# Replacing PE transposes by 32×32 VectorE block transposes (V through a DRAM scratch, cached K and spatial weights pre-blocked by DMA), and deeper weight prefetch

A Trainium2 kernel in Tile, reviewed for correctness before it was run.

## The reference

~~~python
import jax, jax.numpy as jnp
from jax import lax
import numpy as np
D_MODEL = 1024
BATCH = 1
SEQ = 256
DEPTH = 2
DEC_BATCH = 1
DEC_SEQ = 32
PAST_LEN = 256
CHUNK = 64
N_EVEN = (DEPTH + 1) // 2
N_ODD = DEPTH // 2
EPS = 1e-6
FFN_SCALE = 0.5
D_FF = 2816
H_A = 8
DK_A = D_MODEL // H_A
DV_A = D_MODEL // H_A
HGRN_BLOCK = 16
H_B = 8
DH_B = D_MODEL // H_B
Q_BLOCK = 128
GMLP_LEN = 128
D_C = 2 * D_MODEL
G_C = 8
DG_C = D_C // G_C
EVEN_SIZES = (H_A * DK_A, H_A * DK_A, H_A * DV_A, H_A * DV_A, H_B * DH_B, H_B * DH_B, H_B * DH_B)
D_IN_EVEN = 2 * H_A * DK_A + 2 * H_A * DV_A + 3 * H_B * DH_B
D_MIX_EVEN = H_A * DV_A + H_B * DH_B
kernel_name = 'hybrid_hgrn2_stickbreak_gmlp_stream_step'
def _split_points(sizes):
    pts, acc = [], 0
    for s in sizes[:-1]:
        acc += s
        pts.append(acc)
    return pts
def _rms(x, g):
    xf = x.astype(jnp.float32)
    y = xf * lax.rsqrt(jnp.mean(jnp.square(xf), axis=-1, keepdims=True) + EPS)
    return (y * g.astype(jnp.float32)).astype(x.dtype)
def _layernorm(x, g, b):
    xf = x.astype(jnp.float32)
    xc = xf - jnp.mean(xf, axis=-1, keepdims=True)
    y = xc * lax.rsqrt(jnp.mean(jnp.square(xc), axis=-1, keepdims=True) + EPS)
    return (y * g.astype(jnp.float32) + b.astype(jnp.float32)).astype(x.dtype)
def _swiglu(x, w_gate, w_up, w_down):
    return (jax.nn.silu(x @ w_gate) * (x @ w_up)) @ w_down
def _hgrn_lower_bounds(lb_param):
    p = jax.nn.softmax(lb_param.astype(jnp.float32), axis=0)
    return jnp.cumsum(p, axis=0)[:-1]
def _hgrn2(q, k, v, log_f, s0):
    B, T, H, _ = q.shape
    L = HGRN_BLOCK
    n_blk = -(-T // L)
    pad = n_blk * L - T
    def prep(a):
        a = jnp.pad(a, ((0, 0), (0, pad), (0, 0), (0, 0)))
        return jnp.moveaxis(a.reshape(B, n_blk, L, H, a.shape[-1]), 1, 0)
    causal = jnp.tril(jnp.ones((L, L), dtype=bool))
    def step(S, blk):
        qb, kb, vb, lfb = blk
        c = jnp.cumsum(lfb, axis=1)
        diff = c[:, :, None] - c[:, None, :]
        decay = jnp.exp(jnp.where(causal[None, :, :, None, None], diff, -jnp.inf))
        scores = jnp.einsum('bthc,btshc,bshc->bhts', qb, decay, kb)
        o = jnp.einsum('bhts,bshd->bthd', scores, vb) + jnp.einsum('bthc,bhcd->bthd', qb * jnp.exp(c), S)
        c_last = c[:, -1]
        k_dec = kb * jnp.exp(c_last[:, None] - c)
        S_new = jnp.exp(c_last)[..., None] * S + jnp.einsum('bshc,bshd->bhcd', k_dec, vb)
        return S_new, o
    S_fin, o = lax.scan(step, s0, (prep(q), prep(k), prep(v), prep(log_f)))
    o = jnp.moveaxis(o, 0, 1).reshape(B, n_blk * L, H, v.shape[-1])[:, :T]
    return o, S_fin
def _stick_breaking(q, q_pos, k, v, k_pos):
    z = jnp.einsum('bqhd,bkhd->bhqk', q, k, preferred_element_type=jnp.float32) * (DH_B ** -0.5)
    mask = (k_pos[None, :] < q_pos[:, None])[None, None]
    log_stay = jnp.where(mask, jax.nn.log_sigmoid(-z), 0.0)
    log_pass = lax.cumsum(log_stay, axis=3, reverse=True) - log_stay
    w = jnp.where(mask, jnp.exp(jax.nn.log_sigmoid(z) + log_pass), 0.0)
    return jnp.einsum('bhqk,bkhd->bqhd', w.astype(v.dtype), v, preferred_element_type=jnp.float32)
def _mixer_ab(h, w_in, lb, g_out, g_q, g_k, w_out, s0, k_past, v_past):
    B, T, _ = h.shape
    f32 = jnp.float32
    qa, fa, va, ga, qb, kb, vb = jnp.split(h @ w_in, _split_points(EVEN_SIZES), axis=-1)
    heads_a = lambda a: a.reshape(B, T, H_A, -1)
    f = lb + (1.0 - lb) * jax.nn.sigmoid(fa.astype(f32))
    if s0 is None:
        s0 = jnp.zeros((B, H_A, DK_A, DV_A), f32)
    o_a, s_new = _hgrn2(heads_a(jax.nn.silu(qa).astype(f32)), heads_a(1.0 - f),
                        heads_a(va.astype(f32)), heads_a(jnp.log(f)), s0.astype(f32))
    o_a = _rms(o_a, g_out) * jax.nn.sigmoid(heads_a(ga.astype(f32)))
    qb = _rms(qb.reshape(B, T, H_B, DH_B), g_q)
    kb = _rms(kb.reshape(B, T, H_B, DH_B), g_k)
    vb = vb.reshape(B, T, H_B, DH_B)
    if k_past is None:
        nq = T // Q_BLOCK
        q_blocks = jnp.moveaxis(qb.reshape(B, nq, Q_BLOCK, H_B, DH_B), 1, 0)
        q_pos = jnp.arange(T).reshape(nq, Q_BLOCK)
        k_pos = jnp.arange(T)
        o_b = lax.map(lambda a: _stick_breaking(a[0], a[1], kb, vb, k_pos), (q_blocks, q_pos))
        o_b = jnp.moveaxis(o_b, 0, 1).reshape(B, T, H_B, DH_B)
    else:
        P = k_past.shape[1]
        k_all = jnp.concatenate([k_past.astype(kb.dtype), kb], axis=1)
        v_all = jnp.concatenate([v_past.astype(vb.dtype), vb], axis=1)
        o_b = _stick_breaking(qb, P + jnp.arange(T), k_all, v_all, jnp.arange(P + T))
    mix = jnp.concatenate([o_a.reshape(B, T, -1).astype(h.dtype), o_b.reshape(B, T, -1).astype(h.dtype)], axis=-1)
    return mix @ w_out, s_new.astype(h.dtype), kb, vb
def _mixer_c(h, w_in, ln_g, ln_b, w_s, b_s, w_out):
    B, T, _ = h.shape
    u, v = jnp.split(jax.nn.gelu(h @ w_in), 2, axis=-1)
    v = _layernorm(v, ln_g, ln_b)
    L = min(T, GMLP_LEN)
    n = T // L
    pos = jnp.arange(L)
    mask = (pos[None, :] // CHUNK) <= (pos[:, None] // CHUNK)
    ws = jnp.where(mask[None], w_s[:, :L, :L], 0.0).astype(v.dtype)
    vg = v.reshape(B, n, L, G_C, DG_C)
    mixed = jnp.einsum('gij,bnjgc->bnigc', ws, vg) + b_s[:, :L].T[None, None, :, :, None].astype(v.dtype)
    return (u * mixed.reshape(B, T, D_C)) @ w_out, v
def _trunk(x, p, hgrn_state, sb_k, sb_v):
    lbs = _hgrn_lower_bounds(p['ab_lb'])
    new_k, new_v, new_s, new_cv = [], [], [], []
    for l in range(DEPTH):
        x = x + FFN_SCALE * _swiglu(_rms(x, p['ffn1_norm'][l]), p['ffn1_w_gate'][l], p['ffn1_w_up'][l], p['ffn1_w_down'][l])
        h = _rms(x, p['mix_norm'][l])
        if l % 2 == 0:
            e = l // 2
            y, s, k, v = _mixer_ab(h, p['ab_w_in'][e], lbs[e], p['ab_g_out'][e], p['ab_g_q'][e], p['ab_g_k'][e],
                                   p['ab_w_out'][e],
                                   None if hgrn_state is None else hgrn_state[e],
                                   None if sb_k is None else sb_k[e],
                                   None if sb_v is None else sb_v[e])
            new_s.append(s)
            new_k.append(k)
            new_v.append(v)
        else:
            o = l // 2
            y, cv = _mixer_c(h, p['c_w_in'][o], p['c_ln_g'][o], p['c_ln_b'][o], p['c_w_s'][o], p['c_b_s'][o], p['c_w_out'][o])
            new_cv.append(cv)
        x = x + y
        x = x + FFN_SCALE * _swiglu(_rms(x, p['ffn2_norm'][l]), p['ffn2_w_gate'][l], p['ffn2_w_up'][l], p['ffn2_w_down'][l])
    return x, new_k, new_v, new_s, new_cv
def setup_inputs(seed: int = 0) -> dict:
    key = jax.random.key(seed)
    ks = iter(jax.random.split(key, 40))
    nrm = lambda shape, scale: jax.random.normal(next(ks), shape, jnp.float32) * scale
    gain = lambda shape: 1.0 + nrm(shape, 0.02)
    return {
        'x_prompt': nrm((BATCH, SEQ, D_MODEL), 1.0),
        'x_sample': nrm((DEC_BATCH, DEC_SEQ, D_MODEL), 1.0),
        'cache_sb_k': nrm((N_EVEN, DEC_BATCH, PAST_LEN, H_B, DH_B), 1.0),
        'cache_sb_v': nrm((N_EVEN, DEC_BATCH, PAST_LEN, H_B, DH_B), 1.0),
        'state_hgrn': nrm((N_EVEN, DEC_BATCH, H_A, DK_A, DV_A), 0.5),
        'ffn1_norm': gain((DEPTH, D_MODEL)),
        'ffn1_w_gate': nrm((DEPTH, D_MODEL, D_FF), D_MODEL ** -0.5),
        'ffn1_w_up': nrm((DEPTH, D_MODEL, D_FF), D_MODEL ** -0.5),
        'ffn1_w_down': nrm((DEPTH, D_FF, D_MODEL), D_FF ** -0.5),
        'mix_norm': gain((DEPTH, D_MODEL)),
        'ffn2_norm': gain((DEPTH, D_MODEL)),
        'ffn2_w_gate': nrm((DEPTH, D_MODEL, D_FF), D_MODEL ** -0.5),
        'ffn2_w_up': nrm((DEPTH, D_MODEL, D_FF), D_MODEL ** -0.5),
        'ffn2_w_down': nrm((DEPTH, D_FF, D_MODEL), D_FF ** -0.5),
        'ab_w_in': nrm((N_EVEN, D_MODEL, D_IN_EVEN), D_MODEL ** -0.5),
        'ab_lb': nrm((N_EVEN + 1, H_A * DK_A), 0.1),
        'ab_g_out': gain((N_EVEN, H_A, DV_A)),
        'ab_g_q': gain((N_EVEN, DH_B)),
        'ab_g_k': gain((N_EVEN, DH_B)),
        'ab_w_out': nrm((N_EVEN, D_MIX_EVEN, D_MODEL), D_MIX_EVEN ** -0.5),
        'c_w_in': nrm((N_ODD, D_MODEL, 2 * D_C), D_MODEL ** -0.5),
        'c_ln_g': gain((N_ODD, D_C)),
        'c_ln_b': nrm((N_ODD, D_C), 0.02),
        'c_w_s': nrm((N_ODD, G_C, GMLP_LEN, GMLP_LEN), GMLP_LEN ** -0.5),
        'c_b_s': 1.0 + nrm((N_ODD, G_C, GMLP_LEN), 0.1),
        'c_w_out': nrm((N_ODD, D_C, D_MODEL), D_C ** -0.5),
    }
def reference(x_prompt, x_sample, cache_sb_k, cache_sb_v, state_hgrn, ffn1_norm, ffn1_w_gate, ffn1_w_up,
              ffn1_w_down, mix_norm, ffn2_norm, ffn2_w_gate, ffn2_w_up, ffn2_w_down, ab_w_in, ab_lb, ab_g_out,
              ab_g_q, ab_g_k, ab_w_out, c_w_in, c_ln_g, c_ln_b, c_w_s, c_b_s, c_w_out):
    p = {'ffn1_norm': ffn1_norm, 'ffn1_w_gate': ffn1_w_gate, 'ffn1_w_up': ffn1_w_up, 'ffn1_w_down': ffn1_w_down,
         'mix_norm': mix_norm, 'ffn2_norm': ffn2_norm, 'ffn2_w_gate': ffn2_w_gate, 'ffn2_w_up': ffn2_w_up,
         'ffn2_w_down': ffn2_w_down, 'ab_w_in': ab_w_in, 'ab_lb': ab_lb, 'ab_g_out': ab_g_out, 'ab_g_q': ab_g_q,
         'ab_g_k': ab_g_k, 'ab_w_out': ab_w_out, 'c_w_in': c_w_in, 'c_ln_g': c_ln_g, 'c_ln_b': c_ln_b,
         'c_w_s': c_w_s, 'c_b_s': c_b_s, 'c_w_out': c_w_out}
    y_prompt, pk, pv, ps, _ = _trunk(x_prompt, p, None, None, None)
    y_sample, sk, sv, ss, scv = _trunk(x_sample, p, state_hgrn, cache_sb_k, cache_sb_v)
    return (y_prompt, y_sample, jnp.stack(pk), jnp.stack(pv), jnp.stack(ps),
            jnp.stack(sk), jnp.stack(sv), jnp.stack(ss), jnp.stack(scv))
_first_inputs = setup_inputs
def setup_inputs(seed=0):
    import zlib
    import numpy as np
    out = dict(_first_inputs(seed))
    spreads = {}
    factors = {'ffn1_norm': 4.249,
     'ffn2_norm': 5.954,
     'ab_g_out': 30.338,
     'ab_g_q': 200.0,
     'ab_g_k': 26.93,
     'c_ln_g': 21.231,
     'c_ln_b': 21.378,
     'c_b_s': 8.0,
     'cache_sb_k': 4.27,
     'cache_sb_v': 3.061}
    for name, (base, spread) in spreads.items():
        noise = np.random.default_rng([zlib.crc32(name.encode()), seed]).standard_normal(out[name].shape)
        drawn = base * np.exp(spread * noise) if base else spread * noise
        out[name] = __import__('jax').numpy.asarray(drawn.astype(out[name].dtype))
    for name, factor in factors.items():
        out[name] = (out[name] * factor).astype(out[name].dtype)
    return out
_narrow_inputs = setup_inputs
def setup_inputs(seed=0):
    out = dict(_narrow_inputs(seed))
    wider = {'ab_g_q': 5.04, 'ab_g_k': 3.37, 'c_ln_g': 3.16, 'c_ln_b': 3.16}
    for name, times in wider.items():
        mean = out[name].mean()
        out[name] = (mean + times * (out[name] - mean)).astype(out[name].dtype)
    return out
_drawn_inputs = setup_inputs
def setup_inputs(seed=0):
    import zlib
    import numpy as np
    out = dict(_drawn_inputs(seed))
    spreads = {}
    factors = {}
    for name, (base, spread) in spreads.items():
        noise = np.random.default_rng([zlib.crc32(name.encode()), seed]).standard_normal(out[name].shape)
        drawn = base * np.exp(spread * noise) if base else spread * noise
        out[name] = __import__('jax').numpy.asarray(drawn.astype(out[name].dtype))
    for name, factor in factors.items():
        out[name] = (out[name] * factor).astype(out[name].dtype)
    return out
~~~

## The kernel before

This version passed the check below.

Parts that the change does not touch are left out, as marked.

~~~python
from contextlib import ExitStack
import numpy as np
import concourse.bass as bass
from concourse import mybir
F32 = mybir.dt.float32
F32R = mybir.dt.float32r
U8 = mybir.dt.uint8
AF = mybir.ActivationFunctionType
ALU = mybir.AluOpType
PSUM = bass.MemoryType.PSUM
P = 128
D = 1024
KD = D // P
TP = 256
TS = 32
NT = TP + TS
DFF = 2816
KF = DFF // P
PAST = 256
DC = 2048
EPS = 1e-6
HB = 8
LEVELS = (1, 2, 4, 8, 16, 32, 64)
NM = 5
NS = 3
WIN = ((32, 160), (160, 288), (0, 128))
S2 = 2 * TS
N2 = 2 * NT
B1, B2 = slice(S2, S2 + TP), slice(S2 + TP, N2)
def col(w, b):
    a = S2 + TP * w + P * b
    return slice(a, a + P)
ROWS = (P, P, TS)
def shape_constants():
    ident = np.eye(P, dtype=np.float32)
    s = np.arange(P)[:, None]
    t = np.arange(P)[None, :]
    ge = (s <= t).astype(np.float32)
    gep = np.concatenate([ge, np.zeros((P, P), np.float32), ge], 1)
    smp = np.zeros((P, PAST + TS), np.float32)
    smp[:64, PAST:] = np.tile(ge[:TS, :TS], (2, 1))
    lts = np.zeros((P, TS), np.float32)
    lts[:64] = np.tile(1 - ge[:TS, :TS], (2, 1))
    cf = np.concatenate([ident, ident, ident[::-1], gep, smp, lts], 1)
    lv = np.zeros((P, NM, 2, P), np.float32)
    ls = np.zeros((2, 2, TS, NS, 2, TS), np.float32)
    for i, m in enumerate(LEVELS[:NM]):
# ... lines 48 to 51 left out
        for h in range(2):
            ls[i % 2, h, :, i // 2, h].reshape(TS, -1, 2, m)[:, :, 1] = b[:TS, :TS // 2].reshape(TS, -1, m)
    return np.ascontiguousarray(cf), np.concatenate([lv.reshape(P, -1), ls.reshape(P, -1)], 1)
class Lane:
    def __init__(self, rate):
# ... lines 57 to 67 left out
            self.credit = 1.0
            self.go(0)
class Net:
    PIECE = 2
    NORM_RATE = 0.17
    RATES = (0.65, 0.55)
    def __init__(self, tc, ctx, I, O):
        self.tc, self.nc, self.I, self.O = tc, tc.nc, I, O
        e = ctx.enter_context
        self.const = e(tc.tile_pool(name="const", bufs=1))
        self.wraw = e(tc.tile_pool(name="wraw", bufs=3))
        self.wspl = e(tc.tile_pool(name="wspl", bufs=4))
        self.acc = e(tc.tile_pool(name="acc", bufs=2, space=PSUM))
        self.misc = e(tc.tile_pool(name="misc", bufs=4, space=PSUM))
        self.nrm = e(tc.tile_pool(name="nrm", bufs=1))
        self.stream, self.pos = [], 0
        self.raw, self.spl = {}, {}
        self.uid = 0
        self.ahead = None
        self.lanes = []
        self.lv = None
        self.nlane = Lane(self.NORM_RATE)
    def t(self, pool, shape, tag, dt=F32, bufs=None):
        self.uid += 1
        kw = {} if bufs is None else {"bufs": bufs}
        return pool.tile(shape, dt, tag=tag, name=f"{tag}_{self.uid}", **kw)
    def ps(self, name):
        self.uid += 1
        return self.misc.tile([P, 512], F32, tag="ps", name=f"{name}_{self.uid}")
    def pair_ps(self):
        self.uid += 1
        return self.acc.tile([P, 2, 512], F32, tag="acc", name=f"acc_{self.uid}")
    def power(self, x, n):
        r = self.t(self.nrm, [P, 8], "pw", bufs=4)
        self.nc.gpsimd.tensor_tensor(out=r[:, :n], in0=x, in1=self.mhalf[:, :n], op=ALU.pow)
        return r
    def to_tok(self, x, b, name, s=None):
        pv = self.ps(name)
        for w in range(2):
            self.nc.tensor.transpose(pv[:, w * P:w * P + P], x[:, col(w, b)], self.ident)
        if b == 0:
            self.nc.tensor.transpose(pv[:, TP:TP + P], x[:, 0:P] if s is None else s, self.ident)
        return pv
    def windows(self, x, b, name):
        pv = self.ps(name)
        for i, (s, e) in enumerate(WIN):
            self.nc.tensor.transpose(pv[:, i * P:i * P + P], x[:, b, s:e], self.ident)
        return pv
    def to_cols(self, name, b, x, xs):
        pt = self.ps(name)
        for i in range(2):
            self.nc.tensor.transpose(pt[:, i * P:i * P + P], x[:, i], self.ident)
        if b == 0:
            self.nc.tensor.transpose(pt[:, TP:TP + P], xs, self.ident)
        return pt
    def both(self, x):
        return x.rearrange("p h (n t) -> p (h n) t", t=TS)[:, 0:2 * P // TS:P // TS + 1]
    def add_chunk(self, *aps):
        self.stream.append(aps)
    def blocks(self, i):
        return sum(a.shape[0] for a in self.stream[i]) // P if i < len(self.stream) else 0
    def fetch(self, i):
        if i >= len(self.stream) or i in self.raw:
            return
        w = self.t(self.wraw, [P, 8, 256], "wraw")
        k = 0
        for ap in self.stream[i]:
            n = ap.shape[0] // P
            self.nc.sync.dma_start(out=w[:, k:k + n], in_=ap.rearrange("(k p) c -> p k c", p=P))
            k += n
        self.raw[i] = w
    def fetch_part(self, j):
# ... lines 140 to 142 left out
        ap, = self.stream[0]
        self.nc.sync.dma_start(out=self.raw[0][:, n * j:n * j + n],
                               in_=ap[n * j * P:n * (j + 1) * P].rearrange("(k p) c -> p k c", p=P))
    def pieces(self, i):
        if i >= len(self.stream):
            return
        self.fetch(i)
        w, k = self.raw[i], self.blocks(i)
        self.spl[i] = parts = []
        for a in range(0, k, self.PIECE):
            if a % 4 == 0:
                h = self.t(self.wspl, [P, 4, 256], "wh", F32R)
                l = self.t(self.wspl, [P, 4, 256], "wl", F32R)
                parts.append((h, l))
            b = min(a + self.PIECE, k)
            x = slice(a % 4, a % 4 + b - a)
            self.nc.scalar.copy(out=h[:, x], in_=w[:, a:b])
            self.nc.vector.tensor_tensor(
                out=l[:, x], in0=w[:, a:b], in1=h[:, x].bitcast(F32), op=ALU.subtract)
            yield
    def next_chunk(self):
        i = self.pos
        self.pos += 1
        for _ in self.ahead or self.pieces(i):
            pass
        for j in (i + 1, i + 2):
            self.fetch(j)
        self.ahead = self.pieces(i + 1)
        self.rate = -(-self.blocks(i + 1) // self.PIECE) / self.blocks(i)
        self.due = 0.999
        self.raw.pop(i)
        return self.spl.pop(i)
    def tick(self):
        self.due += self.rate
        while self.due >= 1:
            self.due -= 1
            next(self.ahead, None)
        for lane in (self.nlane, *self.lanes):
            lane.go(lane.rate)
    def mm(self, acc, ch, rhs, order, first, last, blocks=(0, 1)):
        hi, lo = rhs
        n = len(order)
        for i, (k, r) in enumerate(order):
            h, l = ch[k // 4]
            k %= 4
            for b in blocks:
# ... lines 189 to 191 left out
                en = last and i == n - 1
                mm = self.nc.tensor.matmul
                mm(o, lhsT=l[:, k, c], rhs=hi[:, r], start=st, stop=False)
                mm(o, lhsT=h[:, k, c], rhs=lo[:, r], start=False, stop=False)
                mm(o, lhsT=h[:, k, c], rhs=hi[:, r], start=False, stop=en)
            if blocks[0] == 1 or len(blocks) == 2:
                self.tick()
    KORD = [(k, k) for k in range(KD)]
    def opening(self):
        acc = self.pair_ps()
        self.pos = 1
        self.due = self.rate = 0.0
        mm = self.nc.tensor.matmul
        def products(k):
            h, l = self.spl[0][k // 4]
# ... lines 207 to 213 left out
        self.raw.pop(0)
        return acc
    def in_chunk(self):
        if self.pos == 0:
            return self.opening()
        if self.pos == 2:
            acc = tuple(self.ps("acc")[:, :NT] for _ in range(2))
# ... lines 221 to 223 left out
        ch = self.next_chunk()
        self.mm(acc, ch, (self.xh, self.xl), self.KORD, True, True)
        self.nlane.drain()
        return acc if self.pos == 3 else pair
    def evac(self, pool, tag, bufs=None, acc=None):
        acc = acc or self.in_chunk()
        x = self.t(pool, [P, 2, NT], tag, bufs=bufs)
        if isinstance(acc, tuple):
            for b in range(2):
                self.nc.vector.tensor_tensor(out=x[:, b], in0=acc[b], in1=self.rb[:, b], op=ALU.mult)
            return x
        self.nc.vector.tensor_tensor(out=x, in0=acc[:, :, :NT], in1=self.rb, op=ALU.mult)
        return x
    def evac_heads(self, pool, tag, bufs=None):
        acc = self.in_chunk()
        x = self.t(pool, [P, N2], tag, bufs=bufs)
# ... lines 240 to 337 left out
    FPARTS = ((0, 8), (8, 16), (16, 22))
# ... lines 339 to 345 left out
    def ffn(self, gnext):
        nc = self.nc
        with self.tc.tile_pool(name=f"ffn{self.uid}", bufs=2, reuse_waits="tile") as pool:
# ... lines 349 to 359 left out
    GROUPS = (("f", 1), ("q", 0), ("v", 2), ("g", 3), ("bv", 6), ("bk", 5), ("bq", 4))
# ... lines 361 to 371 left out
    def mixer_ab(self, gnext):
        nc, I = self.nc, self.I
        with self.tc.tile_pool(name="ab", bufs=1, reuse_waits="tile") as pool:
            self.hidden(pool, 16)
            T = lambda tag, shape: self.t(pool, shape, tag)
# ... lines 377 to 389 left out
            for p in range(HB // 2):
                d = {}
                for n, _ in self.GROUPS:
                    if n == "v":
                        acc = self.in_chunk()
                        v = d[n] = T("v", [P, S2 + N2])
                        for o, c in ((v[:, 0:2 * S2].rearrange("p (r h t) -> p r h t", r=2, h=2), slice(0, TS)),
                                     (v[:, S2:][:, B1], slice(TS, 160)), (v[:, S2:][:, B2], slice(160, NT))):
                            i0, i1 = acc[:, :, c], self.rb[:, :, c]
                            if c.start == 0:
                                one = lambda a: a.rearrange("p h (r t) -> p r h t", r=1).broadcast_to([P, 2, 2, TS])
                                i0, i1 = one(i0), one(i1)
                            else:
# ... lines 403 to 417 left out
            for j in range(2):
                for i in range(2):
                    self.mm(acc[j], self.next_chunk(), hid, two[i], i == 0, False)
            for lane in (la, lb):
                lane.drain()
            self.lanes = []
            for j in range(2):
                ch = self.next_chunk()
                self.last(j, acc[j], ch, hid, three, False, 1.0, gnext)
            self.out_proj([*two, three], 1.0, gnext, 2)
    def hgrn(self, p, pool, d):
        nc, I, O = self.nc, self.I, self.O
        tt, mul = nc.vector.tensor_tensor, ALU.mult
        mm = nc.tensor.matmul
        T = lambda tag, shape=[P, N2], bufs=None: self.t(pool, shape, tag, bufs=bufs)
        heads = lambda x: x.rearrange("p (h t) -> p h t", h=2)
        S0 = T("S0", [P, 2, P])
        nc.sync.dma_start(out=S0, in_=I["state_hgrn"][0, 0, 2 * p:2 * p + 2].rearrange("h c d -> c h d"))
        f, q, v = d["f"], d["q"], d["v"]
        Pp = f
        nc.scalar.activation(out=f, in_=f, func=AF.Sigmoid)
        for b in range(2):
            h = 2 * p + b
            for x in (f[:, TS * b:TS * b + TS], f[:, S2:].rearrange("p (w h t) -> p h w t", w=2, h=2)[:, b]):
                nc.vector.tensor_scalar(out=x, in0=x, scalar1=self.lbc[:, h:h + 1],
                                        scalar2=self.lb[:, h:h + 1], op0=mul, op1=ALU.add)
        k = T("k")
        nc.vector.tensor_scalar(out=k, in0=f, scalar1=-1.0, scalar2=1.0, op0=mul, op1=ALU.add)
        sq = T("tmp")
        nc.scalar.activation(out=sq, in_=q, func=AF.Sigmoid)
        tt(out=q, in0=q, in1=sq, op=mul)
        qk = T("tmp")
        tt(out=qk, in0=q, in1=k, op=mul)
        E = T("E")
        nc.gpsimd.memset(E, 1.0)
        yield
        vt = T("vt", [P, 5, P])
        vw = lambda b: vt[:, 3 * b:3 * b + 2]
        vs = vt[:, 2]
        for b in range(2):
            pv = self.to_tok(v[:, S2:], b, "vt", v[:, 0:P])
            n = 3 - b
            nc.scalar.copy(out=vt[:, 3 * b:3 * b + n], in_=pv[:, :n * P].rearrange("p (w c) -> p w c", c=P))
            yield
        sc, SS = T("sc", [P, 2, TP]), self.SS
        def halves(m):
            return lambda x, a, e: x[:, a:e].rearrange("p (n two m) -> p n two m", two=2, m=m)
        def back(x, m):
            return x.rearrange("p (h n two m) -> p h n two m", h=2, two=2, m=m)
        def products(m):
            i = LEVELS.index(m)
            V = halves(m)
            QK = T("QK", [P, S2 + N2], 2)
            X = QK[:, S2:]
            lo = 0 if m <= 16 else S2
            e = B1.stop
            A = V(X, lo, e)[:, :, 0]
            Z = back(X[:, B1], m)[:, :, ::-1, 1, ::-1]
            if m == 1:
                nc.scalar.copy(out=A, in_=V(k, lo, e)[:, :, 0])
                nc.scalar.copy(out=Z, in_=back(k[:, B2], m)[:, :, :, 0])
            else:
                tt(out=A, in0=V(k, lo, e)[:, :, 0], in1=V(E, lo, e)[:, :, 0], op=mul)
                tt(out=Z, in0=back(k[:, B2], m)[:, :, :, 0], in1=back(E[:, B2], m)[:, :, :, 0], op=mul)
            tt(out=X[:, B2].rearrange("p (n m) -> p n m", m=m), in0=V(q, S2, N2)[:, :, 1], in1=V(Pp, S2, N2)[:, :, 1], op=mul)
            if m <= 16:
                tt(out=V(X, 0, S2)[:, :, 1], in0=V(q, 0, S2)[:, :, 1], in1=V(Pp, 0, S2)[:, :, 1], op=mul)
            if i in (1, 3):
                nc.gpsimd.tensor_copy(out=QK[:, 0:S2], in_=last[0][:, S2:2 * S2])
            last[0] = QK
            return QK
        last = [None]
        def widen(m):
            V = halves(m)
            lo = 0 if m <= 16 else S2
            A, B = (lambda x: V(x, lo, N2)[:, :, 0]), (lambda x: V(x, lo, N2)[:, :, 1])
            pe = lambda x: x[..., m - 1:m].broadcast_to(A(E).shape)
            if m == 1:
                nc.scalar.copy(out=A(E), in_=B(Pp))
# ... lines 497 to 499 left out
        def scores(QK, i):
            ps = self.ps("sc")
            X = QK[:, S2:]
            for b in range(2):
                mm(ps[:, b * P:b * P + P], lhsT=X[:, col(0, b)],
                   rhs=X[:, B2].rearrange("p (w h t) -> p w h t", w=2, h=2)[:, :, b], start=True, stop=True)
            if i in (1, 3):
                mm(ps[:, TP:TP + P], lhsT=QK[:, 0:P], rhs=QK[:, 0:P], start=True, stop=True)
            if i == 4:
                mm(ps[:, TP:TP + S2], lhsT=X[:, 0:P], rhs=X[:, 0:S2], start=True, stop=True)
            return ps
        def place(ps, i, m):
            if m <= 16:
# ... lines 513 to 515 left out
                if i in (1, 3, 4):
                    for j in range(2 if i < 4 else 1):
                        r = slice(64 * j, 64 * j + 64)
                        nc.vector.copy_predicated(SS[r, 0:64], self.ls[r, i // 2], ps[r, TP + 64 * j:TP + 64 * j + 64])
                return
            fr = ps[:, 0:256].rearrange("p (h t) -> p h t", h=2)
            for n in range(64 // m):
# ... lines 523 to 526 left out
        for w, c in ((0, slice(0, B1.stop)), (1, B2)):
# ... lines 528 to 530 left out
            if w == 0:
                QK = products(1)
# ... lines 533 to 538 left out
        for i, m in enumerate(LEVELS):
# ... lines 540 to 545 left out
            QK = nxt
# ... lines 547 to 559 left out
        for b in range(2):
            pk = self.to_tok(kd, b, "kt")
            kt = T("kt", [P, 2, P], 2)
            nc.scalar.copy(out=kt, in_=pk[:, :TP].rearrange("p (w c) -> p w c", c=P))
            if b == 0:
                for h in range(2):
                    r = slice(TS * h, TS * h + TS)
                    nc.scalar.copy(out=ktz[r, h], in_=pk[r, TP:TP + P])
            kts.append(kt)
            yield
        for b in range(2):
            kt = kts[b]
            pn = self.ps("S")
            for w, (x, y) in enumerate(((kt[:, 0], vw(b)[:, 0]), (kt[:, 1], vw(b)[:, 1]), (ktz[:, b], vs))):
                mm(pn[:, w * P:w * P + P], lhsT=x, rhs=y, start=True, stop=True)
            nc.scalar.copy(out=S1[:, b], in_=pn[:, 0:128])
            for w, S, c in ((0, S1, col(1, b).stop - 1), (1, S0, TS * b + TS - 1)):
# ... lines 577 to 579 left out
        for w, o in ((0, O[4]), (1, O[7])):
            nc.sync.dma_start(out=o[0, 0, 2 * p:2 * p + 2].rearrange("h c d -> c h d"), in_=Sn[:, w])
        g = d["g"]
        nc.scalar.activation(out=g, in_=g, func=AF.Sigmoid)
        po = []
        junk = T("on", [P, 384])
        so, ms = T("so", [P, 8]), T("oms", [P, 8])
        for b in range(2):
            o = self.ps("o")
            mm(o[:, 0:128], lhsT=sc[:, b, 0:128], rhs=vw(b)[:, 0], start=True, stop=True)
            mm(o[:, 128:256], lhsT=sc[:, b, 128:256], rhs=vw(b)[:, 1], start=True, stop=False)
            mm(o[:, 128:256], lhsT=q[:, col(1, b)], rhs=S1[:, b], start=False, stop=True)
            if b == 0:
                mm(o[:, TP:384], lhsT=SS, rhs=vs, start=True, stop=False)
                mm(o[:, TP:384], lhsT=qz[:, 0], rhs=S0[:, 0], start=False, stop=False)
                mm(o[:, TP:384], lhsT=qz[:, 1], rhs=S0[:, 1], start=False, stop=True)
            for w in range(3 - b):
                nc.scalar.activation(out=junk[:, 0:P], in_=o[:, w * P:w * P + P], func=AF.Square,
                                     accum_out=so[:, 3 * b + w:3 * b + w + 1])
            po.append(o)
            yield
        nc.vector.tensor_scalar(out=ms[:, :5], in0=so[:, :5], scalar1=1.0 / P, scalar2=EPS, op0=mul, op1=ALU.add)
# ... lines 602 to 604 left out
        for b in range(2):
            on = T("on", [P, 384])
            for w in range(3 - b):
                nc.scalar.activation(out=on[:, w * P:w * P + P], in_=po[b][:, w * P:w * P + P], func=AF.Copy,
                                     scale=rs[:, 3 * b + w:3 * b + w + 1])
            yield
            pt = self.to_cols("oT", b, on[:, :TP].rearrange("p (w c) -> p w c", c=P), on[:, TP:])
            parts = [(b, slice(TS, NT), pt[:, :TP])]
            if b == 0:
                parts += [(h, slice(0, TS), pt[:, TP + TS * h:TP + TS * h + TS]) for h in range(2)]
            for h, c, x in parts:
                go = self.gc["go"] + 2 * p + h
                nc.vector.scalar_tensor_tensor(out=g[:, h, c], in0=x, scalar=self.cols[:, go:go + 1],
                                               in1=g[:, h, c], op0=mul, op1=mul)
            yield
        self.put(2 * p, g)
        yield
    def stick_keys(self, p, pool, d):
        nc, I, O = self.nc, self.I, self.O
        mul = ALU.mult
        T = lambda tag, shape=[P, 2, NT], bufs=None: self.t(pool, shape, tag, bufs=bufs)
        hs = slice(2 * p, 2 * p + 2)
        pk = T("pk", [P, 2, 2, P])
        nc.sync.dma_start(out=pk, in_=I["cache_sb_k"][0, 0, :, hs, :].rearrange("(w s) h d -> s w h d", s=P))
        pv = T("pv", [P, 2, 2, P])
        nc.sync.dma_start(out=pv, in_=I["cache_sb_v"][0, 0, :, hs, :].rearrange("(w s) h d -> s w h d", s=P))
        k, v = d["bk"], d["bv"]
        kt, vt = T("bkt", [P, 5, P]), T("bvt", [P, 5, P])
        kn = T("kn", [P, 2, PAST + NT])
        yield
        pts = []
        junk = T("on", [P, 384])
        ms, ks = T("kms", [P, 8]), T("ks", [P, 8])
        for b in range(2):
            pt = self.to_tok(k, b, "kt")
            for w in range(3 - b):
                nc.scalar.activation(out=junk[:, 0:P], in_=pt[:, w * P:w * P + P], func=AF.Square,
                                     accum_out=ms[:, 3 * b + w:3 * b + w + 1])
            pts.append(pt)
            yield
        nc.vector.tensor_scalar(out=ks[:, 0:5], in0=ms[:, 0:5], scalar1=1.0 / P, scalar2=EPS, op0=mul, op1=ALU.add)
        r = self.power(ks[:, 0:5], 5)
        for b in range(2):
            pt = self.to_tok(v, b, "bvt")
            n = 3 - b
            nc.scalar.copy(out=vt[:, 3 * b:3 * b + n], in_=pt[:, :n * P].rearrange("p (w d) -> p w d", d=P))
            yield
        for b in range(2):
            for w in range(3 - b):
                i = 3 * b + w
                nc.vector.scalar_tensor_tensor(out=kt[:, i], in0=pts[b][:, w * P:w * P + P],
                                               scalar=r[:, i:i + 1], in1=self.gk, op0=mul, op1=mul)
            pt = self.ps("pkT")
            for w in range(2):
                nc.tensor.transpose(pt[:, w * P:w * P + P], pk[:, w, b], self.ident)
            nc.scalar.copy(out=kn[:, b, 0:PAST], in_=pt[:, :PAST])
            yield
        for b in range(2):
            pn = self.to_cols("kn", b, kt[:, 3 * b:3 * b + 2], kt[:, 2])
            nc.scalar.copy(out=kn[:, b, PAST + TS:], in_=pn[:, :TP])
            if b == 0:
                nc.scalar.copy(out=kn[:, :, PAST:PAST + TS], in_=pn[:, TP:TP + 64].rearrange("p (h t) -> p h t", h=2))
            yield
        for x, op, os in ((kt, O[2], O[5]), (vt, O[3], O[6])):
            for b in range(2):
                h = 2 * p + b
                nc.sync.dma_start(out=op[0, 0, :, h, :].rearrange("(w t) d -> t w d", t=P), in_=x[:, 3 * b:3 * b + 2])
                nc.sync.dma_start(out=os[0, 0, :, h, :], in_=x[TS * b:TS * b + TS, 2])
        d.update(kn=kn, bvt=vt, pv=pv)
    def stick(self, p, pool, d):
        nc = self.nc
        tt, mul = nc.vector.tensor_tensor, ALU.mult
        mm = nc.tensor.matmul
        T = lambda tag, shape=[P, 2, NT], bufs=None: self.t(pool, shape, tag, bufs=bufs)
        q, kn, vt, pv = d["bq"], d["kn"], d["bvt"], d["pv"]
        NK = PAST + TS
        junk = T("on", [P, 384])
        ms, rn = T("qms", [P, 8]), T("rn", [P, 8])
        for b in range(2):
            pt = self.to_tok(q, b, "ss")
            for w in range(3 - b):
                i = 3 * b + w
                nc.scalar.activation(out=junk[:, 0:P], in_=pt[:, w * P:w * P + P], func=AF.Square,
                                     accum_out=ms[:, i:i + 1])
            yield
        gq = self.cols[:, self.gc["gq"]:self.gc["gq"] + 1]
        qz = self.bqz
        nc.scalar.activation(out=self.both(qz), in_=q[:, 0:S2].rearrange("p (h t) -> p h t", h=2), func=AF.Copy, scale=gq)
        nc.scalar.activation(out=q[:, S2:], in_=q[:, S2:], func=AF.Copy, scale=gq)
        nc.vector.tensor_scalar(out=ms[:, 0:5], in0=ms[:, 0:5], scalar1=P * EPS, scalar2=None, op0=ALU.add)
        r = self.power(ms[:, 0:5], 5)
# ... lines 696 to 698 left out
        for b in range(2):
            mm(pz[:, :NK], lhsT=qz[:, b], rhs=kn[:, b, 0:NK], start=(b == 0), stop=(b == 1))
        Bs, Bo = self.Bz[0:64], T("Bo", [64, TS])
        Cs = self.Cs
        nc.scalar.activation(out=Cs[:, 0:NK], in_=pz[0:64, :NK], func=AF.Sigmoid, scale=rn[0:64, 2:3])
        nc.scalar.activation(out=Bs[:, 0:PAST], in_=pz[0:64, 0:PAST], func=AF.Sigmoid, scale=r[0:64, 2:3])
        nc.scalar.activation(out=Bo, in_=pz[0:64, PAST:NK], func=AF.Sigmoid, scale=r[0:64, 2:3])
        tt(out=Bo, in0=Bo, in1=self.lts[0:64], op=mul)
        yield
        B = []
        for b in range(2):
            pz = self.ps("z")
            mm(pz[:, 0:128], lhsT=q[:, col(0, b)], rhs=kn[:, b, NK:NK + P], start=True, stop=True)
            mm(pz[:, 128:384], lhsT=q[:, col(1, b)], rhs=kn[:, b, NK:], start=True, stop=True)
            C, Bz = self.C[b], T("Bz", [P, 384], 2)
            for w, c in ((0, slice(0, 128)), (1, slice(128, 384))):
# ... lines 715 to 717 left out
            two = Bz.rearrange("p (n s) -> p n s", s=P)[:, 0:3:2]
            nc.gpsimd.affine_select(out=two, in_=two, pattern=[[0, 2], [-1, P]], base=0, channel_multiplier=1,
                                    compare_op=ALU.is_gt, fill=0.0)
            B.append(Bz)
            yield
        for C, x, ge, n in ((Cs, Bs, self.ges[0:64], NK), (self.C[0], B[0], self.gep, 384), (self.C[1], B[1], self.gep, 384)):
# ... lines 724 to 727 left out
            else:
                tt(out=x[:, 0:PAST], in0=x[:, 0:PAST], in1=C[:, 1:PAST + 1], op=mul)
                for b in range(2):
                    r = slice(TS * b, TS * b + TS)
                    tt(out=x[r, PAST + TS * b:PAST + TS * b + TS], in0=Bo[r], in1=C[r, PAST + 1:n + 1], op=mul)
            yield
        ws = T("ws", [P, 3, 64])
        pw = self.ps("wTs")
        for w in range(3):
            nc.tensor.transpose(pw[:, w * P:w * P + P], self.Bz[:, w * P:w * P + P], self.ident)
        nc.scalar.copy(out=ws, in_=pw[:, :384].rearrange("p (w t) -> p w t", t=P)[:, :, 0:64])
        kk = 8 + 2 * p
        def store(k, t, x):
            nc.scalar.copy(out=self.hh[:, k, t], in_=x)
            nc.vector.tensor_tensor(out=self.hl[:, k, t], in0=x, in1=self.hh[:, k, t].bitcast(F32), op=ALU.subtract)
        def turned(b):
            pw = self.ps("wT")
            for i in range(3):
                nc.tensor.transpose(pw[:, i * P:i * P + P], B[b][:, i * P:i * P + P], self.ident)
            wT = T("wT", [P, 384])
            nc.scalar.copy(out=wT, in_=pw[:, :384])
            return wT
        wT = turned(0)
        yield
        po = self.ps("ob")
        mm(po[:, 0:S2], lhsT=vt[:, 2], rhs=ws[:, 2], start=True, stop=False)
        for b in range(2):
            t = slice(TS * b, TS * b + TS)
            for w in range(2):
                mm(po[:, t], lhsT=pv[:, w, b], rhs=ws[:, w, t], start=False, stop=(b == 1 and w == 1))
        store(slice(kk, kk + 2), slice(0, TS), po[:, 0:S2].rearrange("p (h t) -> p h t", h=2))
        yield
        for b in range(2):
            po = self.ps("ob")
            mm(po[:, 0:256], lhsT=vt[:, 3 * b], rhs=wT[:, 0:256], start=True, stop=False)
            mm(po[:, 128:256], lhsT=vt[:, 3 * b + 1], rhs=wT[:, 256:384], start=False, stop=True)
            if b == 0:
                wT = turned(1)
            store(kk + b, slice(TS, NT), po[:, :TP])
            yield
    def c_stream(self):
        w = self.I["c_w_in"][0]
        for n in list(range(8, 16)) + list(range(8)):
            self.add_chunk(w[:, n * 256:n * 256 + 256])
        wo = self.I["c_w_out"][0]
        for j in range(KD // 2):
            c = slice(j * 256, j * 256 + 256)
            self.add_chunk(wo[0:D, c])
            self.add_chunk(wo[D:DC, c])
    C_RATE = 0.5
    C_LAG = 3
    def mixer_c(self, gnext):
        nc, I, O = self.nc, self.I, self.O
        tt, mul, add = nc.vector.tensor_tensor, ALU.mult, ALU.add
        mm = nc.tensor.matmul
        N = DC // 256
        with self.tc.tile_pool(name="c", bufs=1, reuse_waits="tile") as pool:
            self.hidden(pool, 16)
            T = lambda tag, shape, bufs=None: self.t(pool, shape, tag, bufs=bufs)
            lane = Lane(self.C_RATE)
            self.lanes = [lane]
            J = N // 2
            vt, vs, vc = T("vt", [P, 2, DC]), T("vs", [P, J, P]), T("vc", [P, J, P])
            st = T("st", [P, 3, 4, 6])
            nc.gpsimd.memset(st, 0.0)
            rs = T("RS", [P, 8, P + TS])
            bs = T("BS", [P, 8, P + TS])
            wsT = T("wsT", [P, 8, P + TS])
            wsB = T("wsB", [P, J, P])
            nc.gpsimd.memset(wsB, 0.0)
            nc.gpsimd.memset(wsT[:, :, P:], 0.0)
            def spatial_weights():
                bsr = I["c_b_s"][0]
                nc.gpsimd.dma_start(out=bs[:, :, 0:P], in_=bsr.partition_broadcast(P))
                nc.gpsimd.dma_start(out=bs[:, :, P:], in_=bsr[:, 0:TS].partition_broadcast(P))
                wst = T("wsl", [P, 8, P])
                nc.gpsimd.dma_start(out=wst, in_=I["c_w_s"][0].rearrange("g i j -> i g j"))
                yield
                for g in range(0, 8, 4):
                    pt = self.ps("wsT")
                    for i in range(4):
                        nc.tensor.transpose(pt[:, i * P:i * P + P], wst[:, g + i], self.ident)
                    nc.scalar.copy(out=wsT[:, g:g + 4, 0:P], in_=pt.rearrange("p (g i) -> p g i", i=P))
                    yield
                nc.scalar.copy(out=wsT[:TS, :, P:], in_=wsT[:TS, :, 0:TS])
                for k in range(4):
                    r = slice(TS * k, TS * k + TS)
                    nc.scalar.copy(out=wsB[r, :, r], in_=wsT[:TS, k // 2::2, 0:TS])
                nc.vector.memset(wsT[64:, :, 0:64], 0.0)
                yield
            def row_sums():
                wsh, wsl = (self.t(pool, [P, 8, P + TS], n, F32R) for n in ("wsh", "wsl"))
                nc.scalar.copy(out=wsh, in_=wsT)
                yield
                nc.vector.tensor_tensor(out=wsl, in0=wsT, in1=wsh.bitcast(F32), op=ALU.subtract)
                for _ in range(4):
                    yield
                for a, e in ((0, 3), (3, 6), (6, 8)):
                    pt = self.ps("RS")
                    n = (e - a) * (P + TS)
                    mm(pt[:, :n], lhsT=self.onr, rhs=wsl[:, a:e], start=True, stop=False)
                    mm(pt[:, :n], lhsT=self.onr, rhs=wsh[:, a:e], start=False, stop=True)
                    nc.scalar.copy(out=rs[:, a:e], in_=pt[:, :n].rearrange("p (g i) -> p g i", i=P + TS))
                    yield
            def tokens(n, v):
                yield
                pv = self.ps("vt")
                for w in range(2):
                    for b in range(2):
                        s, e = WIN[w]
                        a = 256 * w + P * b
                        nc.tensor.transpose(pv[:, a:a + P], v[:, b, s:e], self.ident)
                nc.scalar.copy(out=vt[:, :, n * 256:n * 256 + 256], in_=pv.rearrange("p (w c) -> p w c", w=2))
                yield
                if n % 2:
                    j = n // 2
                    pv = self.ps("vs")
                    nc.tensor.transpose(pv[:, :P], vc[:, j], self.ident)
                    nc.scalar.copy(out=vs[:, j], in_=pv[:, :P])
                    for w in range(2):
                        nc.vector.bn_stats(st[:, w, j], vt[:, w, (n - 1) * 256:(n + 1) * 256])
                    yield
            spw = spatial_weights()
# ... lines 851 to 864 left out
            def statistics():
                mv = state["mv"] = T("mv", [P, 3, 2])
                sp = T("sp", [P, 6])
                nc.vector.bn_stats(sp, vs.rearrange("p j c -> p (j c)"))
                for k in range(4):
                    nc.vector.tensor_copy(out=st[0:TS, 2, k], in_=sp[TS * k:TS * k + TS])
# ... lines 871 to 962 left out
    def setup(self, st):
# ... lines 964 to 968 left out
        NC = 384 + 384 + PAST + TS + TS
        cf = c.tile([P, P], F32, name="ident")
        cfr = self.cfr = c.tile([P, NC - P], F32, name="cfr")
# ... lines 972 to 988 left out
        self.ones = c.tile([P, P], F32, name="ones")
# ... lines 990 to 996 left out
        self.onr = c.tile([P, P], F32R, name="onr")
        nc.gpsimd.tensor_copy(out=self.onr, in_=self.ones)
        self.eps = c.tile([P, 1], F32, name="eps")
        nc.gpsimd.memset(self.eps, EPS)
        self.junk = c.tile([P, 1], F32, name="junk")
        self.mhalf = c.tile([P, 8], F32, name="mhalf")
        nc.vector.memset(self.mhalf, -0.5)
        self.ms = c.tile([P, 4], F32, name="ms")
        nc.vector.memset(self.ms, 1.0)
        self.cols = c.tile([P, P], F32, name="cols")
        g0 = c.tile([P, 8], F32, name="g0")
        nc.vector.tensor_copy(out=g0, in_=pr[:, :8])
        self.xT = c.tile([P, KD, NT], F32, name="xT")
        self.xh = c.tile([P, KD, NT], F32R, name="xh")
        self.xl = c.tile([P, KD, NT], F32R, name="xl")
        self.first = lambda products: self.first_block(st, (xs[:, 0], xs[:, 1], xq), g0, spare, products)
        self.nlane.rate = 0.2
    WARM = (9, 1)
# ... lines 1015 to 1081 left out
    def constants(self):
        nc, I, c = self.nc, self.I, self.const
        self.lv = c.tile([P, NM, 256], U8, name="lv")
        self.ls = c.tile([P, NS, 2 * TS], U8, name="ls")
# ... lines 1086 to 1111 left out
    def lower_bounds(self):
        nc = self.nc
        T = lambda tag, n: self.t(self.st, [P, n], tag)
# ... lines 1115 to 1128 left out
        self.lb, self.lbc = (self.const.tile([P, 8], F32, name=n) for n in ("lb", "lbc"))
# ... lines 1130 to 1154 left out
def program(tc, I, O):
    with ExitStack() as ctx:
        n = Net(tc, ctx, I, O)
        W = lambda name, l: I[name][l]
# ... lines 1159 to 1163 left out
        n.setup(start.enter_context(tc.tile_pool(name="start", bufs=1)))
# ... lines 1165 to 1170 left out
_INS = ['x_prompt', 'x_sample', 'cache_sb_k', 'cache_sb_v', 'state_hgrn', 'ffn1_norm', 'ffn1_w_gate',
# ... lines 1172 to 1174 left out
_OUTS = [(1, TP, D), (1, TS, D), (1, 1, TP, HB, P), (1, 1, TP, HB, P), (1, 1, HB, P, P),
         (1, 1, TS, HB, P), (1, 1, TS, HB, P), (1, 1, HB, P, P), (1, 1, TS, DC)]
def kernel(**inputs):
# ... lines 1178 to 1183 left out
    for name, a in [(n, np.ascontiguousarray(inputs[n])) for n in _INS] + [("cf", cf), ("lv", lv)]:
        arrays[f"in_{name}_dram"] = a
        I[name] = nc.dram_tensor(f"in_{name}_dram", a.shape, mybir.dt.from_np(a.dtype), kind="ExternalInput").ap()
    O = [nc.dram_tensor(f"out_{i}_dram", s, F32, kind="ExternalOutput").ap() for i, s in enumerate(_OUTS)]
# ... lines 1188 to 1192 left out
~~~

## The change

The change takes transposes off TensorE, the shared PSUM slots and the ScalarE evacuations. V of both branches of `mixer_ab` is block-transposed on VectorE, stored to a DRAM scratch tile with the blocks in their final places, and loaded back token-major in one or two DMAs. Cached K and the gMLP spatial weights are loaded already rearranged by block, so a single VectorE block transpose finishes each. Weight chunks are also fetched one chunk further ahead.

~~~diff
--- before.py
+++ after.py
@@ -79,8 +79,9 @@
         self.wspl = e(tc.tile_pool(name="wspl", bufs=4))
         self.acc = e(tc.tile_pool(name="acc", bufs=2, space=PSUM))
         self.misc = e(tc.tile_pool(name="misc", bufs=4, space=PSUM))
         self.nrm = e(tc.tile_pool(name="nrm", bufs=1))
+        self.rows = e(tc.tile_pool(name="rows", bufs=2, space=bass.MemoryType.DRAM))
         self.stream, self.pos = [], 0
         self.raw, self.spl = {}, {}
         self.uid = 0
         self.ahead = None
@@ -119,8 +120,18 @@
             self.nc.tensor.transpose(pt[:, i * P:i * P + P], x[:, i], self.ident)
         if b == 0:
             self.nc.tensor.transpose(pt[:, TP:TP + P], xs, self.ident)
         return pt
+    def to_rows(self, y, x):
+        nc = self.nc
+        n = y.shape[1]
+        for i, e in x:
+            nc.vector.transpose(y[:, i:i + e.shape[1]], e)
+        rows = self.t(self.rows, [n, P], "rows")
+        to = rows.rearrange("(n t) (a c) -> a t n c", t=TS, a=4)
+        for q in range(4):
+            nc.sync.dma_start(out=to[q], in_=y[TS * q:TS * q + TS].rearrange("t (n c) -> t n c", c=TS))
+        return rows
     def both(self, x):
         return x.rearrange("p h (n t) -> p (h n) t", t=TS)[:, 0:2 * P // TS:P // TS + 1]
     def add_chunk(self, *aps):
         self.stream.append(aps)
@@ -164,9 +175,9 @@
         i = self.pos
         self.pos += 1
         for _ in self.ahead or self.pieces(i):
             pass
-        for j in (i + 1, i + 2):
+        for j in (i + 1, i + 2, i + 3):
             self.fetch(j)
         self.ahead = self.pieces(i + 1)
         self.rate = -(-self.blocks(i + 1) // self.PIECE) / self.blocks(i)
         self.due = 0.999
@@ -451,15 +462,13 @@
         E = T("E")
         nc.gpsimd.memset(E, 1.0)
         yield
         vt = T("vt", [P, 5, P])
-        vw = lambda b: vt[:, 3 * b:3 * b + 2]
-        vs = vt[:, 2]
-        for b in range(2):
-            pv = self.to_tok(v[:, S2:], b, "vt", v[:, 0:P])
-            n = 3 - b
-            nc.scalar.copy(out=vt[:, 3 * b:3 * b + n], in_=pv[:, :n * P].rearrange("p (w c) -> p w c", c=P))
-            yield
+        vw = lambda b: vt[:, 1 + b:5:2]
+        vs = vt[:, 0]
+        rows = self.to_rows(T("QK", [P, S2 + N2], 2), [(0, v)])
+        nc.sync.dma_start(out=vt, in_=rows.rearrange("(i t) c -> t i c", t=P))
+        yield
         sc, SS = T("sc", [P, 2, TP]), self.SS
         def halves(m):
             return lambda x, a, e: x[:, a:e].rearrange("p (n two m) -> p n two m", two=2, m=m)
         def back(x, m):
@@ -623,15 +632,21 @@
         nc, I, O = self.nc, self.I, self.O
         mul = ALU.mult
         T = lambda tag, shape=[P, 2, NT], bufs=None: self.t(pool, shape, tag, bufs=bufs)
         hs = slice(2 * p, 2 * p + 2)
-        pk = T("pk", [P, 2, 2, P])
-        nc.sync.dma_start(out=pk, in_=I["cache_sb_k"][0, 0, :, hs, :].rearrange("(w s) h d -> s w h d", s=P))
+        pk = T("pk", [P, 2, PAST])
+        for h in range(2):
+            rows = I["cache_sb_k"][0, 0, :, 2 * p + h, :].rearrange("(b c) (a r) -> a c b r", c=TS, a=4)
+            for a in range(4):
+                nc.sync.dma_start(out=pk[TS * a:TS * a + TS, h].rearrange("c (b r) -> c b r", r=TS), in_=rows[a])
         pv = T("pv", [P, 2, 2, P])
         nc.sync.dma_start(out=pv, in_=I["cache_sb_v"][0, 0, :, hs, :].rearrange("(w s) h d -> s w h d", s=P))
         k, v = d["bk"], d["bv"]
         kt, vt = T("bkt", [P, 5, P]), T("bvt", [P, 5, P])
-        kn = T("kn", [P, 2, PAST + NT])
+        rows = self.to_rows(T("kn", [P, 2 * (PAST + NT)])[:, 0:N2], [(0, v)])
+        nc.sync.dma_start(out=vt[:, 0], in_=rows[0:P])
+        nc.sync.dma_start(out=vt[:, 1:], in_=rows[S2:].rearrange("(i t) c -> t i c", t=P))
+        kn = T("kn", [P, 2 * (PAST + NT)]).rearrange("p (h t) -> p h t", h=2)
         yield
         pts = []
         junk = T("on", [P, 384])
         ms, ks = T("kms", [P, 8]), T("ks", [P, 8])
@@ -644,33 +659,25 @@
             yield
         nc.vector.tensor_scalar(out=ks[:, 0:5], in0=ms[:, 0:5], scalar1=1.0 / P, scalar2=EPS, op0=mul, op1=ALU.add)
         r = self.power(ks[:, 0:5], 5)
         for b in range(2):
-            pt = self.to_tok(v, b, "bvt")
-            n = 3 - b
-            nc.scalar.copy(out=vt[:, 3 * b:3 * b + n], in_=pt[:, :n * P].rearrange("p (w d) -> p w d", d=P))
-            yield
-        for b in range(2):
             for w in range(3 - b):
                 i = 3 * b + w
                 nc.vector.scalar_tensor_tensor(out=kt[:, i], in0=pts[b][:, w * P:w * P + P],
                                                scalar=r[:, i:i + 1], in1=self.gk, op0=mul, op1=mul)
-            pt = self.ps("pkT")
-            for w in range(2):
-                nc.tensor.transpose(pt[:, w * P:w * P + P], pk[:, w, b], self.ident)
-            nc.scalar.copy(out=kn[:, b, 0:PAST], in_=pt[:, :PAST])
+            nc.vector.transpose(kn[:, b, 0:PAST], pk[:, b])
             yield
         for b in range(2):
             pn = self.to_cols("kn", b, kt[:, 3 * b:3 * b + 2], kt[:, 2])
             nc.scalar.copy(out=kn[:, b, PAST + TS:], in_=pn[:, :TP])
             if b == 0:
                 nc.scalar.copy(out=kn[:, :, PAST:PAST + TS], in_=pn[:, TP:TP + 64].rearrange("p (h t) -> p h t", h=2))
             yield
-        for x, op, os in ((kt, O[2], O[5]), (vt, O[3], O[6])):
-            for b in range(2):
-                h = 2 * p + b
-                nc.sync.dma_start(out=op[0, 0, :, h, :].rearrange("(w t) d -> t w d", t=P), in_=x[:, 3 * b:3 * b + 2])
-                nc.sync.dma_start(out=os[0, 0, :, h, :], in_=x[TS * b:TS * b + TS, 2])
+        for b in range(2):
+            h = 2 * p + b
+            for x, s, op, os in ((kt[:, 3 * b:3 * b + 2], kt[:, 2], O[2], O[5]), (vt[:, 1 + b:5:2], vt[:, 0], O[3], O[6])):
+                nc.sync.dma_start(out=op[0, 0, :, h, :].rearrange("(w t) d -> t w d", t=P), in_=x)
+                nc.sync.dma_start(out=os[0, 0, :, h, :], in_=s[TS * b:TS * b + TS])
         d.update(kn=kn, bvt=vt, pv=pv)
     def stick(self, p, pool, d):
         nc = self.nc
         tt, mul = nc.vector.tensor_tensor, ALU.mult
@@ -749,19 +756,19 @@
             return wT
         wT = turned(0)
         yield
         po = self.ps("ob")
-        mm(po[:, 0:S2], lhsT=vt[:, 2], rhs=ws[:, 2], start=True, stop=False)
+        mm(po[:, 0:S2], lhsT=vt[:, 0], rhs=ws[:, 2], start=True, stop=False)
         for b in range(2):
             t = slice(TS * b, TS * b + TS)
             for w in range(2):
                 mm(po[:, t], lhsT=pv[:, w, b], rhs=ws[:, w, t], start=False, stop=(b == 1 and w == 1))
         store(slice(kk, kk + 2), slice(0, TS), po[:, 0:S2].rearrange("p (h t) -> p h t", h=2))
         yield
         for b in range(2):
             po = self.ps("ob")
-            mm(po[:, 0:256], lhsT=vt[:, 3 * b], rhs=wT[:, 0:256], start=True, stop=False)
-            mm(po[:, 128:256], lhsT=vt[:, 3 * b + 1], rhs=wT[:, 256:384], start=False, stop=True)
+            mm(po[:, 0:256], lhsT=vt[:, 1 + b], rhs=wT[:, 0:256], start=True, stop=False)
+            mm(po[:, 128:256], lhsT=vt[:, 3 + b], rhs=wT[:, 256:384], start=False, stop=True)
             if b == 0:
                 wT = turned(1)
             store(kk + b, slice(TS, NT), po[:, :TP])
             yield
@@ -800,15 +807,16 @@
                 bsr = I["c_b_s"][0]
                 nc.gpsimd.dma_start(out=bs[:, :, 0:P], in_=bsr.partition_broadcast(P))
                 nc.gpsimd.dma_start(out=bs[:, :, P:], in_=bsr[:, 0:TS].partition_broadcast(P))
                 wst = T("wsl", [P, 8, P])
-                nc.gpsimd.dma_start(out=wst, in_=I["c_w_s"][0].rearrange("g i j -> i g j"))
+                rows = I["c_w_s"][0].rearrange("g (b c) (a r) -> a c (g b) r", c=TS, a=4)
+                for a in range(4):
+                    nc.gpsimd.dma_start(out=wst[TS * a:TS * a + TS].rearrange("c g (b r) -> c (g b) r", r=TS),
+                                        in_=rows[a])
                 yield
-                for g in range(0, 8, 4):
-                    pt = self.ps("wsT")
-                    for i in range(4):
-                        nc.tensor.transpose(pt[:, i * P:i * P + P], wst[:, g + i], self.ident)
-                    nc.scalar.copy(out=wsT[:, g:g + 4, 0:P], in_=pt.rearrange("p (g i) -> p g i", i=P))
+                for g in range(0, 8, 2):
+                    for i in range(2):
+                        nc.vector.transpose(wsT[:, g + i, 0:P], wst[:, g + i])
                     yield
                 nc.scalar.copy(out=wsT[:TS, :, P:], in_=wsT[:TS, :, 0:TS])
                 for k in range(4):
                     r = slice(TS * k, TS * k + TS)
~~~

## The check

The check is the build for the chip, then a run in the instruction-level simulator with its race detector on. The run must end, and the outputs must be finite and agree with the reference within bounds. The ways it can end:

A. it passes
B. a data race: two accesses to the same memory (SBUF, PSUM or DRAM) that nothing orders, a PSUM bank conflict among them
C. a semaphore race: a wait that different increments can meet, or an increment or clear that is not ordered with a wait and can change what the wait sees
D. deadlock or hang: instructions wait on each other for ever, whether the build finds the cycle, the simulator stops, or the run times out
E. NaN or inf turns up in an output or on the way
F. wrong values: finite, but they differ from the reference by more than the check allows
G. a read of memory that was never written or still holds another tile's data, or an access out of bounds
H. the build refuses the kernel: no space, an operand or instruction that the hardware rules do not allow, or a check of the builder such as low-precision accumulation
I. the chip stops the program with an error

## The review, before the run

**Block algebra in `to_rows`.** The Trainium skill's "VectorE: DVE Perf Modes" page says the VectorE transpose turns each 32×32 block in place. So `y[32q+t, 32n+c] = v[32q+c, 32n+t]`. The store view `"(n t) (a c) -> a t n c"` puts this at `rows[32n+t, 32q+c]`, which is token-major. The widths 640 and 576 give n = 20 and 18, and the four DMAs cover every scratch byte.

**hgrn V.** `v` is `[P, 640]`: 128 columns of duplicated sample tokens, then B1 and B2. Reading `"(i t) c -> t i c"` makes i=0 the old `v[:, 0:P]` transpose. After it, i = 1..4 are col(0,0), col(0,1), col(1,0), col(1,1). `vw(b) = vt[:, 1 + b:5:2]` picks 1+b and 3+b, which are windows 0 and 1 of head b. `vs = vt[:, 0]` is the old `vt[:, 2]`.

**Stick V.** `rows[0:P]` equals the old `x[:, 0:P]` transpose, including its 64 trailing rows from B1. `rows[S2:]` is 512 rows and fills indices 1..4. Both matmul sites in `stick` and the output DMAs moved to 0, 1+b and 3+b consistently. `kt` keeps its 3b+w layout, and its stores still use it.

**Cached K.** `pk[32a+c, h, 32b+r] = K[32b+c, 32a+r]`. After the block transpose, `kn[32a+r, h, 32b+c]` holds the same element, so rows are channels and columns are tokens, as before.

**Spatial weights.** `wst[32a+c, g, 32b+r] = w[g, 32b+c, 32a+r]`, so `wsT[j, g, i]` comes out as before. The `(g b)` merge is legal on both sides: 16384 = 4·4096 in DRAM and 128 = 4·32 in SBUF. The mask memset and sample copies still follow in program order.

**DRAM scratch ordering.** `rows` is a Tile tile, so the read-back waits for the four stores. All accesses to one scratch tile are emitted inside one generator step. The two shapes share a tag.

**SBUF scratch reuse.**
- The extra QK tile is released once its four stores finish. `products` then alternates over two slots as before, and no read depends on which slot it gets.
- The first `kn` tile is fully written over 0:576, stored, and then replaced by the real `kn`. With one slot, the real tile's first write waits for the stores.
- The scratch's own first write waits for the previous pair's `kn` reads in `stick`. In the expected sequential lane these come earlier in the code. The lane wiring is not shown.

**Weight prefetch.** Fetching i+1, i+2 and i+3 with `wraw` bufs=3 makes chunk i+3 reuse chunk i's slot. `for _ in self.ahead or self.pieces(i)` has already emitted every read of chunk i. The wait therefore points only at earlier work. Popping `raw` after the fetch is harmless because every read of chunk i is already emitted.

**PSUM.** Use only falls: the `vt`, `bvt`, `pkT` and `wsT` tiles vanish. `pts` still holds two of four slots, and the work that frees them needs no other PSUM tile.

**Space, dtype and DMA rules.** `kn` (1088 words), `pk` (512) and `vt` keep their size per partition. Everything is fp32, and the transposes only move data. Every new DMA has a contiguous last dim of 32 words (128 bytes). That is slow but legal, and far below the descriptor limit: 1024 runs in the largest.

**VectorE hazards.** The transposes have one SBUF input and full partitions, so the two-input quadrant hazard does not arise.

**Least trusted place.** `spatial_weights` now yields six times instead of four, and hgrn and `stick_keys` yield fewer times. The mixer_c code that advances `spw` is not shown. A fixed count of `next` calls there would leave `wsT` unfinished, while a lane that is drained would not care. The early first write of `kn` comes next, because it leans on lane order.

A 0.81, B 0.03, C 0.01, D 0.05, E 0.01, F 0.03, G 0.02, H 0.03, I 0.01.

Forecast: A

## The result

The version passed the check. It also gave the right result on a Trainium2 chip.

## Which parts matter

Each of these was run through the same check:

- the change without its part at lines 627 to 633 (from `pk = T("pk", [P, 2, 2, P])`) of the kernel before: was refused by the build ("  line 1190, in kernel: with _tile.TileContext(nc) as tc:")
- the change without its part at lines 668 to 753 (from `for x, op, os in ((kt, O[2], O[5]), (vt, O[3], O[6])):`) of the kernel before: gave wrong values ("output 0 (1, 256, 1024): relative error 9.096e-06 (under 2e-2 is asked for); farthest at (0, 88, 422): -15.211136817932129 for -15.226083755493164 / output 1 (1, 32, 1024): relative error 1.139e-01 (under 2e-2 is asked for); farthest at (0, 6, 658): -34.11898422241211 for -46.1095085144043 / output 2 (1, 1, 256, 8, 128): relative error 9.680e-07 (under 2e-2 is asked for); farthest at (0, 0, 93, 7, 55): -24.715232849121094 for -24.7150936126709")
- the change without its part at lines 762 to 810 (from `mm(po[:, 0:256], lhsT=vt[:, 3 * b], rhs=wT[:, 0:256], start=True, stop`) of the kernel before: gave wrong values ("output 0 (1, 256, 1024): relative error 1.071e-01 (under 2e-2 is asked for); farthest at (0, 100, 174): -18.496070861816406 for -34.724510192871094 / output 1 (1, 32, 1024): relative error 2.033e-06 (under 2e-2 is asked for); farthest at (0, 12, 951): -26.66958236694336 for -26.669384002685547 / output 2 (1, 1, 256, 8, 128): relative error 9.680e-07 (under 2e-2 is asked for); farthest at (0, 0, 93, 7, 55): -24.715232849121094 for -24.7150936126709")

## Why

**Block placement of V.** VectorE turns each 32×32 block in place, so `to_rows` must move the blocks. After `nc.vector.transpose`, `y[32q+t, 32n+c]` is `v[32q+c, 32n+t]`. The store through `rows.rearrange("(n t) (a c) -> a t n c", t=TS, a=4)` puts it at row 32n+t, column 32q+c, which is token-major. The roles of n and q cannot be swapped: n runs to 20 or 18, while the 128 columns of `rows` hold only four blocks.

**The new order of `vt`.** Both loads produce index 0 for the first 128 columns (the sample slot), then col(0,0), col(0,1), col(1,0), col(1,1). Head b's windows therefore sit at 1+b and 3+b, where they used to be at 3b and 3b+1. The runs confirm that the reading sites must follow.

- Without the part at lines 668 to 753, the sample matmul keeps `vt[:, 2]`, now head 1, window 0. Output 1 is off by 1.139e-01, while output 0 stays at 9.096e-06.
- Without the part at lines 762 to 810, head 0 reads indices 0 and 1, and head 1 reads 3 and 4. Correct would be 1, 3 and 2, 4. Output 0 is off by 1.071e-01, and output 1 stays at 2.033e-06. That run also restores the old spatial-weight load and transposes, which stand on their own.

The printed lines of these two runs stop at output 2, so the effect on the V cache outputs is not visible.

**DRAM scratch.** Four stores and the read-back all go out on `nc.sync`. The Trainium skill's "DMA: Bandwidth & Descriptors" page says that sharing a queue does not make a later DMA see an earlier one's write; a wait on completion does. `rows` comes from a Tile pool, so that wait is generated from the tile's accesses. The stores and loads of one scratch tile lie before the same `yield`.

**SBUF scratch.** The scratch under tag `kn` is written and stored, then the real `kn` takes the single slot. In code order the holder's four stores come first. The waiter, `nc.vector.transpose(kn[:, b, 0:PAST], pk[:, b])`, comes later, so it waits only on earlier work. The scratch's own first write waits for the previous pair's reads of `kn`. The lane order behind that is in lines left out, and the passing build supports it. In hgrn, `last[0]` is set inside `products` and not by `to_rows`, so the extra `QK` tile is not taken for an earlier level's data.

**Cached K and spatial weights.** The loads place `K[32b+c, 32a+r]` at `pk[32a+c, h, 32b+r]`, so one block transpose yields channel rows and token columns. The weights use the same scheme per group. A plain token-major load would leave the off-diagonal blocks in the wrong places (not run). Leaving out lines 627 to 633 was refused by the build. That part also holds the only new writer of `vt` in `stick_keys`, and the message does not say which rule stopped it.

**Prefetch.** With `bufs=3`, `fetch(i + 3)` takes chunk i's slot. The loop `for _ in self.ahead or self.pieces(i)` has already emitted every read of chunk i, so the holder precedes the waiter. Fetching before that loop could have left reads of chunk i later in the code than the load that wants its slot (not run).

**Not settled.** No run isolates the hgrn part, the prefetch depth or the cached-K layout alone.

## On a chip

A simulator pass would leave open whether the DRAM store-to-load ordering and the VectorE block transposes behave the same on silicon. The shown result states that the version also gave the right result on a Trainium2 chip, which closes this for that run. Whether the 128-byte runs of the stores and of the pre-blocked loads cost time is not shown by any run here.

## The review in hindsight

The forecast was right. What decided it was the index work: the review derived that `vt` now holds the sample slot at 0 and head b at 1+b and 3+b, then checked that every reader had moved. The two wrong-value runs show that a missed matmul reader in `stick` fails the check.

Its least-trusted place, the changed number of yields in `spatial_weights`, turned out harmless: the version with six yields passes, as the one with four did. The statement "Every new DMA has a contiguous last dim of 32 words" is inaccurate: it does not hold for the read-backs into `vt`, whose rows are 128 words. Nothing depended on it.

## What to carry to other kernels

When a transpose moves to VectorE, write out where each 32×32 block lands, because the engine turns blocks but does not move them; something else has to do the moving, here the load or store. When a buffer's index order changes, list every reader, including output stores and matmul operands: one group of readers left on the old order gave finite results about 11% off. When a DRAM scratch is written and read back, rely on a tracked dependency and not on queue order.
